# A change to a kernel

A Trainium2 kernel in raw Bass. Each change is traced through the code before it is run; then its result is given, and at the end why.

## The inputs

From the reference program:

~~~python
D_MODEL = 1024
BATCH = 1
SEQ = 256
DEPTH = 1
CONV_WIDTH = 512
CONV_K = 3
N_HEADS = 8
HEAD_DIM = 64
V_DIM = 2 * HEAD_DIM
ATTN_QK = N_HEADS * 2 * HEAD_DIM
ATTN_V = N_HEADS * V_DIM
Q_BLOCK = 128
N_BUCKETS = 32
MAX_DISTANCE = 128
N_EXPERTS = 32
TOP_K = 4
D_EXPERT = D_MODEL
SWIGLU_ALPHA = 1.702
SWIGLU_LIMIT = 7.0
MOE_BLOCK = 256
D_IN = 3 * CONV_WIDTH + 2 * ATTN_QK + ATTN_V + 2 * D_MODEL
EPS = 1e-6
kernel_name = "hybrid_conv_diffattn_moe_adaln_block"
_drawn_inputs = setup_inputs
def setup_inputs(seed: int = 0) -> dict:
    key = jax.random.key(seed)
    ks = jax.random.split(key, 32)
    f32 = jnp.float32
    L = DEPTH
    def nrm(k, shape, scale):
        return jax.random.normal(k, shape, f32) * scale
    return {
        'x': nrm(ks[0], (BATCH, SEQ, D_MODEL), 1.0),
        'c': nrm(ks[1], (BATCH, D_MODEL), 1.0),
        'w_ada': nrm(ks[2], (L, D_MODEL, 6 * D_MODEL), 0.5 * D_MODEL ** -0.5),
        'b_ada': nrm(ks[3], (L, 6 * D_MODEL), 0.02),
        'norm1_g': 1.0 + nrm(ks[4], (L, D_MODEL), 0.02),
        'norm2_g': 1.0 + nrm(ks[5], (L, D_MODEL), 0.02),
        'w_in': nrm(ks[6], (L, D_MODEL, D_IN), D_MODEL ** -0.5),
        'conv_w': nrm(ks[7], (L, CONV_K, CONV_WIDTH), CONV_K ** -0.5),
        'conv_b': nrm(ks[8], (L, CONV_WIDTH), 0.02),
        'w_out_conv': nrm(ks[9], (L, CONV_WIDTH, D_MODEL), CONV_WIDTH ** -0.5),
        'lambda_q1': nrm(ks[10], (L, HEAD_DIM), 0.1),
        'lambda_k1': nrm(ks[11], (L, HEAD_DIM), 0.1),
        'lambda_q2': nrm(ks[12], (L, HEAD_DIM), 0.1),
        'lambda_k2': nrm(ks[13], (L, HEAD_DIM), 0.1),
        'subln_g': 1.0 + nrm(ks[14], (L, V_DIM), 0.02),
        'w_o_attn': nrm(ks[15], (L, ATTN_V, D_MODEL), ATTN_V ** -0.5),
        'w_merge': nrm(ks[16], (L, D_MODEL, D_MODEL), D_MODEL ** -0.5),
        'w_router': nrm(ks[17], (L, D_MODEL, N_EXPERTS), D_MODEL ** -0.5),
        'b_router': nrm(ks[18], (L, N_EXPERTS), 0.01),
        'w_gate_up': nrm(ks[19], (L, N_EXPERTS, D_MODEL, 2 * D_EXPERT), D_MODEL ** -0.5),
        'b_gate_up': nrm(ks[20], (L, N_EXPERTS, 2 * D_EXPERT), 0.02),
        'w_down': nrm(ks[21], (L, N_EXPERTS, D_EXPERT, D_MODEL), D_EXPERT ** -0.5),
        'b_down': nrm(ks[22], (L, N_EXPERTS, D_MODEL), 0.02),
        'rel_bias_table': nrm(ks[23], (N_BUCKETS, N_HEADS), 0.5),
        'normf_g': 1.0 + nrm(ks[24], (D_MODEL,), 0.02),
    }
def setup_inputs(seed=0):
    import zlib
    import numpy as np
    out = dict(_drawn_inputs(seed))
    spreads = {}
    factors = {'norm1_g': 4.313,
     'norm2_g': 27.712,
     'conv_b': 57.152,
     'lambda_q1': 200.0,
     'lambda_q2': 200.0,
     'subln_g': 179.748,
     'b_router': 56.64,
     'b_gate_up': 64.0,
     'b_down': 200.0,
     'normf_g': 24.77,
     'lambda_k2': 6.813,
     'rel_bias_table': 7.046}
    for name, (base, spread) in spreads.items():
        noise = np.random.default_rng([zlib.crc32(name.encode()), seed]).standard_normal(out[name].shape)
        drawn = base * np.exp(spread * noise) if base else spread * noise
        out[name] = __import__('jax').numpy.asarray(drawn.astype(out[name].dtype))
    for name, factor in factors.items():
        out[name] = (out[name] * factor).astype(out[name].dtype)
    return out
~~~

## The kernel

This version passes the check below. Parts that the changes do not touch are left out, as marked.

~~~python
import math
from contextlib import ExitStack
import numpy as np
import concourse.bass as bass
from concourse import mybir
F32 = mybir.dt.float32
F32R = mybir.dt.float32r
I32 = mybir.dt.int32
ALU = mybir.AluOpType
ACT = mybir.ActivationFunctionType
AX = mybir.AxisListType.X
P = 128
D = 1024
S = 256
KD = D // P
# ... lines 16 to 23 left out
E = 32
TOPK = 4
F = 1024
CAP = 64
# ... lines 28 to 33 left out
SLOT = 2048
NSLOT = 6
UP_SLOTS = 4
TWICE = 4
ROUNDS = -(-S // CAP)
CATCH_UP = 8
LAST_PARTS = [(0, 0), (1, 0), (0, 1), (1, 1)]
# ... lines 41 to 47 stand in the diff
NSMALL = 1300
Q0, K0, V0, Q1, K1, V1, CB, CC, CU, GA0, GA1, GB0, GB1, OC0, OC1, WO0, WO1, MG0, MG1 = range(19)
PANEL_COL = {CB: 0, CC: 512, CU: 1024, Q0: 1536, Q1: 2048, K0: 2560, K1: 3072, V0: 3584, V1: 4096,
             GA0: 4608, GA1: 5120, GB0: 5632, GB1: 6144}
CHUNKS = [(p, j) for j in range(2) for p in (Q0, K0, V0)]
CHUNKS += [(p, j) for p in range(Q1, 19) for j in range(1 if p in (OC0, OC1) else 2)]
CHUNK_NO = {pj: n for n, pj in enumerate(CHUNKS)}
LAST_CHUNK = {p: CHUNK_NO[(p, 0 if p in (OC0, OC1) else 1)] for p in range(19)}
ADA_FROM = 3
STREAM = [("w", n) for n in range(ADA_FROM)]
_ada = [("ada", b, k) for b in (1, 2) for k in range(KD)]
# ... lines 59 to 62 left out
STAGE, WIDE, WIDE_UNTIL = 3, 5, 16
# ... lines 64 to 75 left out
STAGE_ORDER = sorted(range(STAGE), key=lambda b: _last[b])
STAGE_LAST = [STREAM[_last[b]][1] for b in STAGE_ORDER]
AFTER = {7: [("att", 0)], 8: [("att", 1)], 9: [("att", 2)], 10: [("att", 3)], 11: [("att", 4)], 12: [("att", 5)],
         13: [("att", 6)], 14: [("att", 7)], 15: [("att", 8)], 16: [("att", 9)], 17: [("att", 10)],
# ... lines 80 to 86 stand in the diff
    def value(self):
        return self.n if self.base is None else self.base + self.n
    def done(self, ins):
        self.n += 1
        return ins.then_inc(self.sem, 1)
    def wait(self):
        self.eng.wait_ge(self.sem, self.value())
def dap(ap, offset, dims):
    return bass.AP(tensor=ap.tensor, offset=ap.offset + offset, ap=dims)
def backward(ap, blocks):
    dims = [list(ap.ap[0])]
    if blocks > T:
        dims.append([T * P, blocks // T])
    return bass.AP(tensor=ap.tensor, offset=ap.offset + P - 1, ap=dims + [[P, T], [-1, P]])
def block_kernel(nc, x, c, w_ada, b_ada, norm1_g, norm2_g, w_in, conv_w, conv_b, w_out_conv,
                 lambda_q1, lambda_k1, lambda_q2, lambda_k2, subln_g, w_o_attn, w_merge,
                 w_router, b_router, w_gate_up, b_gate_up, w_down, b_down, rel_bias_table, normf_g,
                 consts, buckets, out):
    with ExitStack() as ctx:
        base = [(nc.sbuf_base + 31) // 32 * 32]
        def region(cols):
            cols = -(-cols // 8) * 8
            base[0] += 4 * cols
            return base[0] - 4 * cols
        def at(name, offset, cols, dt=F32):
            return nc.alloc_sbuf_tensor_at(name, [P, cols], dt, offset=offset)
        def sb(name, cols):
            return at(name, region(cols), cols)
        def sem(name):
            return ctx.enter_context(nc.semaphore(name))
        x_sb = sb("x_sb", T * D)[:, :].rearrange("p (t n) -> p t n", t=T)
        o_xn = region(2048)
# ... lines 119 to 121 left out
        o_q = region(2048)
        r_q = at("r_q", o_q, 2048)
        o_k = region(2048)
        r_k = at("r_k", o_k, 2048)
        r_v = sb("r_v", 2048)
        o_gb = region(2048)
        r_gb = at("r_gb", o_gb, 2048)
# ... lines 129 to 132 left out
        o_bias, o_conv, o_bp, o_gate = region(2048), region(2048), region(2048), region(4096)
        in_order = [region(SLOT) for _ in range(STAGE)]
        o_stage = [in_order[STAGE_ORDER.index(b)] for b in range(STAGE)]
        o_oh, o_ol = region(2048), region(2048)
        o_w = [region(SLOT) for _ in range(4)]
        o_hh, o_hl = region(2048), region(2048)
        assert base[0] <= nc.sbuf_usable_end
        r_bias = at("r_bias", o_bias, 2048)
        r_gate = at("r_gate", o_gate, 4096)
        r_conv = at("r_conv", o_conv, 2048)
        stage = [at(f"stage{n}", o, SLOT) for n, o in enumerate([*o_stage, o_gate, o_gate + 8192])]
        w_hi = [at(f"w_hi{n}", o_w[2 * n], SLOT, F32R)[:, :].rearrange("p (k n) -> p k n", k=4) for n in range(2)]
        w_lo = [at(f"w_lo{n}", o_w[2 * n + 1], SLOT, F32R)[:, :].rearrange("p (k n) -> p k n", k=4) for n in range(2)]
        x_hi = at("x_hi", o_hh, 2048, F32R)[:, :].rearrange("p (k n) -> p k n", k=KD)
        x_lo = at("x_lo", o_hl, 2048, F32R)[:, :].rearrange("p (k n) -> p k n", k=KD)
        o_hi = at("o_hi", o_oh, 2048, F32R)[:, :].rearrange("p (k n) -> p k n", k=KD)
        o_lo = at("o_lo", o_ol, 2048, F32R)[:, :].rearrange("p (k n) -> p k n", k=KD)
        b_parts = at("b_parts", o_bp, 2048, F32R)
        b_hi = b_parts[:, 0:1024].rearrange("p (k n) -> p k n", k=KC)
        b_lo = b_parts[:, 1024:2048].rearrange("p (k n) -> p k n", k=KC)
# ... lines 153 to 160 stand in the diff
        mT = r_q[:, :].rearrange("p (k n) -> p k n", k=KD)
        h_sb = r_q[:, :].rearrange("p (k n) -> p k n", k=KD)
        kT = r_k[:, :].rearrange("p (k n) -> p k n", k=H)
        x1T = r_v[:, :].rearrange("p (k n) -> p k n", k=KD)
# ... lines 165 to 167 left out
        ga = r_gate[:, 0:2048].rearrange("p (k n) -> p k n", k=KD)
        gb = r_gate[:, 2048:4096].rearrange("p (k n) -> p k n", k=KD)
        bada = r_bada[:, :].rearrange("p (b n) -> p b n", b=4)
        mod_q = [r_work[:, 512 * q:512 * q + 512] for q in range(2)]
        mod = [*mod_q, *(bada[:, b, :] for b in range(1, 4))]
# ... lines 173 to 179 left out
        cs32 = r_cu[:, 1288:1544].rearrange("p (k n) -> p k n", k=KD)
# ... lines 181 to 192 left out
        g_rows = r_cu[:, 512:1024]
# ... lines 194 to 199 left out
        ident = cst[:, C_ID:C_ID + 128]
        tri = cst[:, C_TRI:C_TRI + 128]
        ones = cst[:, C_ONE:C_ONE + 128]
# ... lines 203 to 214 left out
        a1 = piece(KD)
        a2 = piece(KD)
        wr = piece(KD * E).rearrange("p (k n) -> p k n", k=KD)
        g2n = piece(KD)
        wra = piece(KD * E).rearrange("p (k n) -> p k n", k=KD)
# ... lines 220 to 238 left out
        ntop = piece(T)
        wsum = piece(T)
        cntm = piece(1)
        over = piece(4)
# ... lines 243 to 249 stand in the diff
        stage_landed = [sem(f"stage{n}_landed") for n in range(WIDE)]
        slot_landed = [sem(f"slot{n}_landed") for n in range(NSLOT + TWICE)]
        ada_used, up_used, down_used = sem("ada_used"), sem("up_used"), sem("down_used")
        x_landed, rows_landed, ada_b_landed = sem("x_landed"), sem("rows_landed"), sem("ada_b_landed")
# ... lines 254 to 256 left out
        wr_landed, late_landed, nf_landed = sem("wr_landed"), sem("late_landed"), sem("nf_landed")
# ... lines 258 to 280 left out
        logits_done, lg_ready, ex_ready, mask_ready, pos_done, comb_ready, routed = (
            sem("logits_done"), sem("lg_ready"), sem("ex_ready"), sem("mask_ready"), sem("pos_done"),
            sem("comb_ready"), sem("routed"))
# ... lines 284 to 297 left out
        def slot(j, parity):
            return NSLOT + j if j < TWICE and parity else j
        def wait_slot(eng, j, m, parity):
            eng.wait_ge(slot_landed[slot(j, parity)], 16 * m + 16 if j < TWICE else 16 * (2 * m + parity) + 16)
# ... lines 302 to 307 left out
        def wait_front_used(eng, what):
            if what[0] == "ada":
                eng.wait_ge(ada_used, KD * what[1] + what[2] + 1)
# ... lines 311 to 321 left out
        def front_source(what, half=0):
            if what[0] == "ada":
                _, b, k = what
                return w_ada[0, P * k:P * k + P, SLOT * b:SLOT * b + SLOT]
            p, j = CHUNKS[what[1]]
            if what[1] < 2:
                first = win[:, 2 * what[1] + half, PANEL_COL[Q0]:PANEL_COL[Q0] + 512]
                return dap(first, 0, [list(first.ap[0]), [PANEL_COL[K0] - PANEL_COL[Q0], 2], [1, 512]])
# ... lines 330 to 334 left out
            return w[:, 4 * j:4 * j + 4, col:col + 512]
        block = ctx.enter_context(nc.Block())
        @block.sync
        def _(sp):
# ... lines 339 to 349 stand in the diff
            def ada_quarter(q):
                for c in range(2):
                    n = 2 * q + c
                    for j in range(4):
                        row = P * (4 * c + j)
                        src = w_ada[0, row:row + P, 0:SLOT].rearrange("p (g q n) -> p g q n", g=2, q=4)[:, :, q, :]
                        dst = ada_first[n][:, 512 * j:512 * j + 512].rearrange("p (g n) -> p g n", g=2)
                        sp.dma_start(dst, src).then_inc(first_landed[n], 16)
                    if n == 0:
                        sp.wait_ge(bada_cleared, 2)
                        for qq in range(2):
                            sp.dma_start(mod_q[qq][0:1, :].rearrange("p (g n) -> p g n", g=2),
                                         dap(b_ada, 256 * qq, [[0, 1], [1024, 2], [1, 256]])).then_inc(ada_b_landed, 16)
                    if n == 1:
                        for i, v in enumerate((lambda_q1, lambda_k1, lambda_q2, lambda_k2)):
                            sp.dma_start(lam_rows[:, i, :], v).then_inc(lam_landed, 16)
            def ada_half():
                for c in range(4):
                    n = 4 + c
                    if n >= 5:
                        sp.wait_ge(ada_used, n - 4)
                    for j in range(2):
                        row = P * (2 * c + j)
                        src = w_ada[0, row:row + P, 0:SLOT].rearrange("p (g h n) -> p g h n", g=2, h=2)[:, :, 1, :]
                        dst = ada_first[n][:, 1024 * j:1024 * j + 1024].rearrange("p (g n) -> p g n", g=2)
                        sp.dma_start(dst, src).then_inc(first_landed[n], 16)
                    if n == 4:
                        for g in range(2):
                            sp.dma_start(bada[32 * g:32 * g + 1, 1, :],
                                         dap(b_ada, 1024 * g + 512, [[0, 1], [1, 512]])).then_inc(ada_h_landed, 16)
            ada_quarter(0)
            for n, what in enumerate(STREAM):
                if what == ("w", 1):
                    ada_quarter(1)
                    sp.dma_start(table, rel_bias_table).then_inc(bias_in, 16)
                    sp.dma_start(hot, buckets).then_inc(bias_in, 16)
# ... lines 386 to 388 left out
                if BEFORE[n] is not None:
                    wait_front_used(sp, STREAM[BEFORE[n]])
                if what[0] == "ada":
                    dst = buf[:, :]
                elif what[1] < 2:
                    dst = buf[:, 1024:2048].rearrange("p (q n) -> p q n", q=2)
                    sp.dma_start(buf[:, 0:1024].rearrange("p (q n) -> p q n", q=2),
                                 front_source(what)).then_inc(landed, 16)
                else:
# ... lines 398 to 432 stand in the diff
                        sp.wait_ge(up_used, UP_SLOTS * i + (j + 1))
                    else:
                        sp.wait_ge(down_used, 2 * i + (j - UP_SLOTS + 1))
# ... lines 436 to 458 stand in the diff
                sp.wait_ge(y_out, n + 1)
                sp.dma_start(out_dram[t, :, cols], x_sb[:, t, cols]).then_inc(stored, 16)
            sp.wait_ge(stored, 16 * 2 * T)
        @block.gpsimd
        def _(pool):
            own = Steps(pool, pool_step)
            def root(dst, src, n, t=0):
                w = slice(t, t + src.shape[1])
                own.done(nc.gpsimd.tensor_scalar(padded[:, w], src, 1.0 / n, EPS, ALU.mult, ALU.add))
                own.wait()
                return nc.gpsimd.tensor_tensor(dst, padded[:, w], minus_half[:, w], ALU.pow)
            def root_of_halves(t):
                own.done(nc.gpsimd.tensor_tensor(stat[:, 4 + t:5 + t], stat[:, 4 + t:5 + t], stat[:, 6 + t:7 + t],
                                                 ALU.add))
                own.wait()
# ... lines 474 to 476 left out
            own.done(nc.gpsimd.memset(minus_half, -0.5))
# ... lines 478 to 499 left out
        def _(pe):
            pe.wait_ge(rows_landed, 16 * 6)
            pe.transpose(ps[:, 7, 0:NVEC], rows, ident[0:NVEC, 0:NVEC]).then_inc(vec_turned, 1)
# ... lines 503 to 513 left out
            def lam_column():
                pe.wait_ge(lam_out, 1)
                pe.matmul(ps[:, 7, 16:17], ones[0:1, :], lam_s[:, 4:5], start=True, stop=True).then_inc(lam_ready, 1)
            def ada_chunk(b, k):
# ... lines 518 to 521 left out
                for g in range(4):
                    m = pe.matmul(ps[32 * g:32 * g + 32, 6, :], cs32[:, k, :], buf[:, 512 * g:512 * g + 512],
                                  start=(k == 0), stop=(k == KD - 1))
                m.then_inc(ada_used, 1)
            def ada_quarter_chunk(q, c):
                if c == 0 and q == 0:
                    pe.wait_ge(c_ready, 1)
                elif c == 0:
# ... lines 530 to 538 left out
                pe.wait_ge(first_landed[4 + c], 32)
                for r in range(4):
                    m = pe.matmul(ps[32 * r:32 * r + 32, 6, :], cs32[:, 2 * c + r // 2, :],
                                  ada_first[4 + c][:, 512 * r:512 * r + 512], start=(c == 0), stop=(c == 3))
                m.then_inc(ada_used, 1)
# ... lines 544 to 550 stand in the diff
                        m = pe.matmul(ps[:, 7, 2 * j:2 * j + 2], row, pair_sum, start=True, stop=True)
                    else:
                        m = pe.transpose(ps[:, 7, j * P:j * P + P], pick, ident)
                m.then_inc(mod_turned, 1)
# ... lines 555 to 560 left out
            def product_pass(n, step):
# ... lines 562 to 567 left out
                elif step == 1:
# ... lines 569 to 588 left out
            def product(n):
# ... lines 590 to 605 left out
                for h in range(2):
# ... lines 607 to 626 left out
                    for group in groups:
                        for i, (out_ap, lhs, rhs) in enumerate(group):
                            first = group is groups[0] and j == 0 and i == 0
                            last = group is groups[-1] and ends and i == len(group) - 1
# ... lines 631 to 636 left out
            def attention(n):
                if n < H:
# ... lines 639 to 647 left out
                    for m in range(2):
                        q, k = qT[HD * m:HD * m + HD, n, :], kT[HD * m:HD * m + HD, n, :]
                        pe.matmul(ps[:, 2 + m, 0:P], q[:, 0:P], k[:, 0:P], start=True, stop=True)
                        mm = pe.matmul(ps[:, 2 + m, P:P + S], q[:, P:S], k, start=True, stop=True)
                    mm.then_inc(scores_done, 1)
                if 1 <= n <= H:
# ... lines 654 to 656 left out
                    for j in range(3):
                        mm = pe.transpose(ps[:, 4, j * P:j * P + P], attn[:, j * P:j * P + P], ident)
                    mm.then_inc(attn_turned, 1)
# ... lines 660 to 671 left out
                if 3 <= n <= H + 2:
# ... lines 673 to 676 left out
                    for t in range(T):
                        mm = pe.transpose(ps[:, 7, t * P:t * P + P], o_n[:, t, :], ident)
                    mm.then_inc(o_turned, 1)
            def mod_step(n):
# ... lines 681 to 692 left out
                for half in range(2):
                    r = 32 * (g + half)
                    mm = pe.matmul(ps[:, 6 + half, :], ones[r:r + 1, :], mod[b][r:r + 1, :], start=True, stop=True)
                mm.then_inc(gate_rows, 1)
            def turn_x1(half, t):
# ... lines 698 to 704 stand in the diff
                    pe.wait_ge(x1T_dve, 1)
                else:
                    pe.wait_ge(x1T_ready, 2 * half + t + 1)
                for k in range(4 * half, 4 * half + 4):
                    mm = pe.matmul(ps[:, 6 + t, 0:E], x1T[:, k, t * P:t * P + P], wra[:, k, :],
                                   start=(k == 0), stop=(k == KD - 1))
                if half:
                    mm.then_inc(logits_done, 1)
            for n in range(len(CHUNKS)):
# ... lines 714 to 730 left out
                elif n in (1, 3):
# ... lines 732 to 740 left out
                if n == ROUTER_BIAS:
                    pe.wait_ge(wra_ready, 1)
                    pe.wait_ge(gates_ready, 2)
                    pe.matmul(ps[:, 7, 0:E], ones, wsh, start=True, stop=True).then_inc(bias_r_done, 1)
# ... lines 745 to 758 left out
            def gate_up_bias(i):
                pe.wait_ge(gu_free, i + 1)
                pe.wait_ge(sel_ready, i + 1)
                for g in range(2):
                    for j in range(2):
                        rows_of = slice(64 * g + 32 * j, 64 * g + 32 * j + 32)
                        pe.matmul(ps[CAP * g:CAP * g + CAP, j, :], sel[rows_of], bgu[rows_of, :],
# ... lines 766 to 771 left out
            pe.matmul(ps[:, 2, E:2 * E], ones, mask[:, 0, :], start=True, stop=False)
            pe.matmul(ps[:, 2, E:2 * E], tri, mask[:, 1, :], start=False, stop=True).then_inc(pos_done, 1)
            pe.matmul(ps[:, 3, 0:E], ones, mask[:, 0, :], start=True, stop=False)
            pe.matmul(ps[:, 3, 0:E], ones, mask[:, 1, :], start=False, stop=True).then_inc(pos_done, 1)
            def gather():
                for t in range(T):
                    for half in range(2):
                        mm = pe.matmul(ps[CAP * half:CAP * half + CAP, 2, :], g_hot[:, t, :],
                                       x_sb[:, t, 512 * half:512 * half + 512], start=(t == 0), stop=(t == T - 1))
                mm.then_inc(gathered, 1)
# ... lines 782 to 788 stand in the diff
            gather()
            start_sum(1, 1)
            turn_gathered(0)
            pe.wait_ge(comb_ready, 2)
            pe.wait_ge(routed, 1)
            for t in range(T):
                mm = pe.transpose(ps[0:E, 3, S + t * P:S + t * P + P], comb[:, t, :], ident)
            mm.then_inc(comb_turned, 1)
# ... lines 797 to 804 left out
            final = pe.value_load(last_pair[0:1, 0:1], min_val=E // 2 - 1, max_val=ROUNDS * E // 2 - 1)
            def pair(m, last):
                for p in range(2):
                    i = 2 * m + p
                    pe.wait_ge(xg_ready, 2 * i + 1)
                    for k in range(KD):
                        if k == 2:
                            pe.wait_ge(xg_ready, 2 * i + 2)
                        if k == 2 and p == 1:
                            pe.wait_ge(wp_ready, i + 1)
# ... lines 815 to 822 stand in the diff
                                col = 2048 * (k % 2) + 1024 * g + 512 * j
                                mm = pe.matmul(ps[CAP * g:CAP * g + CAP, j, :], xg[:, 2 * (k % 4) + k // 4, :],
                                               buf[:, col:col + 512], start=False, stop=(k == KD - 1))
                        if k % 2 == 1:
                            mm.then_inc(up_used, 1)
                    if p == 0:
                        scatter(m)
                    if last and p == 1:
# ... lines 831 to 844 left out
                    for q in range(4):
                        mm = pe.transpose(ps[:, 3, q * P:q * P + P], act_sb[:, q * P:q * P + P], ident)
                    mm.then_inc(act_turned, 1)
                    if not (last and p == 1):
                        turn_gathered(i + 1)
                    pe.wait_ge(aT_ready, i + 1)
                    for q in range(F // P):
# ... lines 852 to 855 left out
                        for half in range(2):
                            col = 1024 * ch + 512 * half
                            mm = pe.matmul(ps[CAP * half:CAP * half + CAP, 3, :], aT[:, ch, CAP * g:CAP * g + CAP],
                                           expert[n][:, col:col + 512], start=(q == 0), stop=(q == F // P - 1))
                        if ch == 3:
                            mm.then_inc(down_used, 1)
# ... lines 862 to 870 left out
        def _(act):
            own = Steps(act, act_step)
            act.dma_start(rows[V_C:V_C + KD, :], c[0].rearrange("(k n) -> k n", n=P)).then_inc(rows_landed, 16)
            act.dma_start(rows[V_G1:V_G1 + KD, :], norm1_g[0].rearrange("(k n) -> k n", n=P)).then_inc(rows_landed, 16)
# ... lines 875 to 878 left out
            for t in range(T):
                act.wait_ge(x_landed, 16 * T)
                act.activation(xn[:, t, :], x_sb[:, t, :], ACT.Square, accum_out=stat[:, t:t + 1]).then_inc(sumsq, 1)
            act.wait_ge(vec_ready, 1)
            act.activation(csig, vecT[:, V_C:V_C + KD], ACT.Sigmoid).then_inc(csig_ready, 1)
# ... lines 884 to 897 left out
            def split(n):
# ... lines 899 to 901 left out
                src = front_chunk(STREAM.index(("w", n)))[0][:, :].rearrange("p (k n) -> p k n", k=4)
                act.activation(w_hi[n % 2], src, ACT.Copy).then_inc(hi_ready, 1)
            def evacuate(p, h):
                src = ps[:, panel_bank(p, h), :]
# ... lines 906 to 928 left out
            def attention(n):
# ... lines 930 to 942 left out
                if 2 <= n <= H + 1:
                    act.wait_ge(pv_done, n - 1)
                    for t in range(T):
                        ins = own.done(act.activation(junk[:, 0:P], ps[:, 5, t * P:t * P + P], ACT.Square,
                                                      accum_out=oss[:, t:t + 1]))
                        own.wait()
# ... lines 949 to 955 left out
            for n, (p, j) in enumerate(CHUNKS):
# ... lines 957 to 965 left out
                    h_parts()
                if n == 3:
                    for g in range(4):
                        act.dma_start(bada[32 * g:32 * g + 1, 2:4, :],
# ... lines 970 to 979 stand in the diff
                    act.wait_ge(ada_used, 5)
                    act.dma_start(bias_t, dap(scratch, 0, [[1, P], [384, H], [1, S]])).then_inc(bias_back, 16)
                for kind, step in AFTER.get(n, []):
                    if kind == "att":
# ... lines 984 to 988 left out
                if n == LATE_LOADS:
                    act.wait_ge(ada_used, 3 * KD)
# ... lines 991 to 1000 left out
            act.activation(scrap[:, 0:1], ones[:, 0:1], ACT.Exp)
            for half in range(2):
                for t in range(T):
# ... lines 1004 to 1006 left out
                    act.activation(junk2, x_sb[:, t, 512 * half:512 * half + 512], ACT.Square,
# ... lines 1008 to 1016 left out
            def read_gathered(i):
                act.wait_ge(gathered, i + 1)
                act.activation(g_rows, ps[:, 2, :], ACT.Copy).then_inc(gathered_read, 1)
            read_gathered(0)
            act.dma_start(nfb, dap(normf_g, 0, [[0, P], [1, D]])).then_inc(nf_landed, 16)
            act.wait_ge(routed, 1)
            final = act.value_load(last_pair[0:1, 0:1], min_val=E // 2 - 1, max_val=ROUNDS * E // 2 - 1)
# ... lines 1024 to 1042 left out
        def _(v):
# ... lines 1044 to 1050 left out
            own.wait()
            v.tensor_copy(cs32, csig.unsqueeze(2).broadcast_to([P, KD, 32])).then_inc(c_ready, 1)
            v.wait_ge(r_x_ready, 1)
            for t in range(T):
                normalise(xn[:, t, :], x_sb[:, t, :], stat[:, 2 + t:3 + t]).then_inc(xn_ready, 1)
# ... lines 1056 to 1058 left out
            own.wait()
            v.tensor_reduce(lam_s[:, 0:2], lam[:, :, 0, :], AX, ALU.add).then_inc(lam_exp, 1)
# ... lines 1061 to 1065 left out
            def bias_and_lam():
                v.wait_ge(lam_exp, 2)
                own.done(v.tensor_tensor(lam_s[:, 4:5], lam_s[:, 3:4], lam_s[:, 2:3], ALU.subtract))
                own.wait()
                v.tensor_scalar(lam_s[:, 4:5], lam_s[:, 4:5], -LAM_INIT, None, ALU.add).then_inc(lam_out, 1)
# ... lines 1071 to 1074 left out
            def mod_rows(b):
                v.wait_ge(ada_used, (2, 4, KD, 2 * KD, 3 * KD)[b])
# ... lines 1077 to 1079 left out
                v.tensor_tensor(mod[b], ps[:, 6, :], mod[b], ALU.add).then_inc(mod_ready, 1)
            def mod_cols(b):
                v.wait_ge(mod_turned, b + 1)
                if b < 2:
                    dst = modT[:, 0:16].rearrange("p (g q j) -> p g q j", g=2, q=4)[:, :, b, :]
                    src = ps[:, 7, 0:4].rearrange("p (g j) -> p g j", g=2)
                elif b == 2:
                    dst = modT[:, 0:16].rearrange("p (g h j) -> p g h j", g=2, h=2)[:, :, 1, :]
                    src = ps[:, 7, 0:8].rearrange("p (j g) -> p g j", g=2)
                else:
                    dst = modT[:, 16 * (b - 2):16 * (b - 1)].rearrange("p (g j) -> p g j", g=4)
                    src = ps[:, 7, :].rearrange("p (j g r) -> p g j r", j=4, r=32)[:, :, :, 0]
                v.tensor_copy(dst, src).then_inc(modT_ready, 1)
            def scale1(b):
                v.wait_ge(modT_ready, b + 1)
                ks = K_OF[b]
                v.scalar_tensor_tensor(out=a1[:, ks], in0=modT[:, M_SC1 + ks.start:M_SC1 + ks.stop], scalar=1.0,
                                       in1=vecT[:, V_G1 + ks.start:V_G1 + ks.stop],
                                       op0=ALU.add, op1=ALU.mult).then_inc(a1_ready, 1)
                v.wait_ge(a1_ready, b + 1)
            def h_parts(b):
# ... lines 1101 to 1110 left out
                own.wait()
                v.wait_ge(h_hi_ready, b + 1 if b < 2 else 4)
                v.tensor_tensor(x_lo[:, ks, :], h_sb[:, ks, :], x_hi[:, ks, :], ALU.subtract).then_inc(h_lo_ready, 1)
            def split(n):
                v.wait_ge(hi_ready, n + 1)
                src = front_chunk(STREAM.index(("w", n)))[0][:, :].rearrange("p (k n) -> p k n", k=4)
                v.tensor_tensor(w_lo[n % 2], src, w_hi[n % 2], ALU.subtract).then_inc(lo_ready, 1)
            def attention(n, between):
                if n < H:
# ... lines 1120 to 1128 left out
                    own.wait()
# ... lines 1130 to 1140 left out
                if n < H:
                    v.wait_ge(exp_done, n + 1)
                    own.done(v.reciprocal(inv, sums))
                    own.wait()
                    own.done(v.tensor_scalar(inv[:, 1:4:2], inv[:, 1:4:2], nlam, None, ALU.mult))
                    own.wait()
# ... lines 1147 to 1150 left out
                    own.wait()
                    if n >= 1:
                        v.wait_ge(attn_turned, n)
                    for b in range(2):
                        ins = v.scalar_tensor_tensor(out=attn[:, segs[b]], in0=logit[:, 0, segs[b]],
# ... lines 1156 to 1172 left out
            def router_weights():
                v.wait_ge(modT_ready, 5)
                v.wait_ge(wr_landed, 48)
                own.done(v.scalar_tensor_tensor(out=a2, in0=modT[:, M_SC2:M_SC2 + KD], scalar=1.0,
                                                in1=g2n, op0=ALU.add, op1=ALU.mult))
                own.wait()
                own.done(v.tensor_tensor(wra, wr, modT[:, M_SH2:M_SH2 + KD].unsqueeze(2).broadcast_to([P, KD, E]),
                                         ALU.mult))
                own.wait()
                own.done(v.tensor_reduce(wsh, wra.rearrange("p k n -> p n k"), AX, ALU.add))
                own.wait()
                v.tensor_tensor(wra, wr, a2.unsqueeze(2).broadcast_to([P, KD, E]), ALU.mult).then_inc(wra_ready, 1)
# ... lines 1185 to 1192 left out
            def conv_tap(j):
                wait_evacuated(v, CU, 0)
                wait_evacuated(v, CU, 1)
                own.wait()
# ... lines 1197 to 1210 left out
            def merge_b(p, h):
# ... lines 1212 to 1216 left out
                v.tensor_tensor(mT[:, 2 * q:2 * q + 2, :], mT[:, 2 * q:2 * q + 2, :], g, ALU.add).then_inc(m_ready, 1)
# ... lines 1218 to 1221 left out
            def residual(half, t):
# ... lines 1223 to 1228 left out
                v.tensor_tensor(x_sb[:, t, cols], x_sb[:, t, cols], tmp, ALU.add).then_inc(x1_ready, 1)
# ... lines 1230 to 1235 left out
            for n, (p, j) in enumerate(CHUNKS):
# ... lines 1237 to 1274 left out
                if n == CONV_TAPS[-1]:
                    own.wait()
# ... lines 1277 to 1283 left out
                if n == ROUTER_BIAS + 1:
                    v.wait_ge(bias_r_done, 1)
                    v.tensor_tensor(brb, brb, ps[:, 7, 0:E], ALU.add).then_inc(bias_r_ready, 1)
# ... lines 1287 to 1290 left out
            def select(e):
                src = quad[:, bass.ds(e, 1)] if not isinstance(e, int) else quad[:, e:e + 1]
                v.tensor_copy(sel, src.broadcast_to([P, CAP])).then_inc(sel_ready, 1)
            select(0)
            v.tensor_copy(scrap[:, 1:2], ones[:, 0:1]).then_inc(gu_free, 1)
# ... lines 1296 to 1303 left out
            own.wait()
            for t in range(T):
                own.done(v.max(top[:, t, :], lg[t][:, 0:E]))
            own.wait()
            own.done(v.tensor_copy(rep[:, :, 0:TOPK], top[:, :, 0:TOPK]))
            v.tensor_scalar(ntop, top[:, :, 0], -1.0, None, ALU.mult).then_inc(lg_ready, 1)
            own.wait()
            for t in range(T):
                own.done(v.match_replace(left[:, t, :], rep[:, t, :], lg[t], -TAKEN))
            own.wait()
# ... lines 1314 to 1318 left out
            own.wait()
            own.done(v.tensor_reduce(wsum, ex, AX, ALU.add))
            own.wait()
            own.done(v.reciprocal(wsum, wsum))
            own.wait()
# ... lines 1324 to 1326 left out
            own.done(v.scalar_tensor_tensor(out=posm, in0=ps[:, 2, 0:2 * E].rearrange("p (t n) -> p t n", t=T),
                                            scalar=1.0, in1=mask, op0=ALU.add, op1=ALU.mult))
            own.wait()
# ... lines 1330 to 1334 left out
            def tokens_in():
# ... lines 1336 to 1338 left out
                src = ps[:, 2, :].rearrange("p (q h n) -> p q h n", q=4, h=2)
                for qs in (slice(0, 2), slice(2, 4)):
                    own.done(v.tensor_tensor(dst[:, qs], src[:, qs], per_chunk(a2, qs), ALU.mult))
                    own.wait()
                    v.tensor_tensor(dst[:, qs], dst[:, qs], per_chunk(modT[:, M_SH2:M_SH2 + KD], qs),
                                    ALU.add).then_inc(xg_ready, 1)
            gather_hot(0)
            v.wait_ge(pos_done, 2)
            own.done(v.tensor_reduce(cntm, ps[:, 3, 0:E], AX, ALU.max))
            own.wait()
            own.done(v.tensor_scalar(over[:, 0:ROUNDS - 1], thr, cntm, None, ALU.is_lt))
            own.wait()
            own.done(v.tensor_reduce(last_f, over[:, 0:ROUNDS - 1], AX, ALU.add))
# ... lines 1352 to 1358 stand in the diff
            v.wait_ge(zeroed, 2)
            v.tensor_copy(st[0:E, :], ps[0:E, 3, S:2 * S]).then_inc(st_ready, 1)
            own.wait()
            final = v.value_load(last_pair[0:1, 0:1], min_val=E // 2 - 1, max_val=ROUNDS * E // 2 - 1)
            def ready(m, p, last):
                i = 2 * m + p
                e, e_next = (2 * m + p) % E, (2 * m + p + 1) % E
                if not (last and p == 1):
# ... lines 1367 to 1376 left out
                own.done(v.tensor_scalar(posm[:, :, bass.ds(e, 1)], posm[:, :, bass.ds(e, 1)], float(-CAP), None,
                                         ALU.add))
            ready(0, 0, False)
            before, per_pair = own.n, 2 * 4
            def pair(m, last):
                for p in range(2):
# ... lines 1383 to 1386 left out
                    v.wait_ge(up_used, UP_SLOTS * (i + 1))
# ... lines 1388 to 1395 left out
                    own.wait()
# ... lines 1397 to 1405 left out
                    for half in range(2):
                        rows_in = slice(CAP * half, CAP * half + CAP)
                        ins = v.tensor_tensor(y2[CAP * p:CAP * p + CAP, 512 * half:512 * half + 512],
# ... lines 1409 to 1462 left out
~~~

## The check

Each version is built for the chip and then run in the instruction-level simulator with its race detector on. The run must end, and the outputs must be finite and agree with the reference within bounds. A version can fail by a data race, a semaphore race, a deadlock, NaN or inf, wrong values, a read of memory that it has not written, or a refusal by the build. The simulator fills memory that was never written with NaN and refuses most reads of bytes that still belong to an earlier tile.

## Change 1, to the kernel above

~~~diff
--- before.py
+++ after.py
@@ -41,7 +41,7 @@
 V_G1, V_CB, V_CW, V_SUB, V_C = 0, 8, 12, 24, 25
 NVEC = 33
 K_OF = [slice(0, 2), slice(2, 4), slice(4, 8)]
-PAIRS = [slice(2 * P * (k // 2) + k % 2, 2 * P * (k // 2) + 2 * P, 2) for k in range(4)]
+FOURS = [slice(k, 4 * P, 4) for k in range(4)]
 M_SH1, M_SC1, M_SH2, M_SC2 = 0, 8, 24, 32
 C_ID, C_TRI, C_ONE, C_IOTA, C_THR, C_PAIR, C_FOUR, C_QUAD = 0, 128, 256, 384, 448, 452, 454, 455
 NCONST = 455 + 32
@@ -80,7 +80,8 @@
          19: [("modt", 0)], 20: [("modt", 1)], 21: [("modt", 2)], 22: [("modt", 3)]}
 LATE_LOADS = 20
 CONV_TAPS, CONV_HI, CONV_LO, ROUTER_WEIGHTS, ROUTER_BIAS, BDOWN_SCALED = (18, 19, 20), 23, 24, 23, 25, 27
-EARLY = {11: 0, 28: 1, 33: 2}
+EARLY = {11: 2, 28: 0, 33: 1}
+REST = [6, 3, 4, 5, 7, 8, 9]
 class Steps:
     def __init__(self, eng, sem):
         self.eng, self.sem, self.n, self.base = eng, sem, 0, None
@@ -153,8 +154,10 @@
         r_bada = at("r_bada", o_bp, 2048)
         ada_first = [at(f"ada_first{n}", o, SLOT)
                      for n, o in enumerate([o_oh, o_ol, o_k, o_gb, o_bias, o_oh, o_ol, o_k])]
-        order = [o_xn, o_bias, o_bp, o_oh, o_q, o_gate + 8192, in_order[1], o_w[0], o_w[2], o_hh]
-        expert = [at(f"expert{n}", o, 2 * SLOT) for n, o in enumerate(order)]
+        order = [o_bias, o_bp, o_xn, o_q, o_gate + 8192, in_order[1], o_oh, o_w[0], o_w[2], o_hh]
+        blocks = [at(f"expert{n}", order[2 * n], 4 * SLOT) for n in range(len(order) // 2)]
+        expert = [blocks[n // 2][:, 2 * SLOT * (n % 2):2 * SLOT * (n % 2) + 2 * SLOT] for n in range(len(order))]
+        assert all(order[n + 1] == order[n] + 8 * SLOT for n in range(0, len(order), 2))
         xn = r_xn[:, :].rearrange("p (t n) -> p t n", t=T)
         hT = r_ht[:, :].rearrange("p (k n) -> p k n", k=KD)
         qT = r_q[:, :].rearrange("p (k n) -> p k n", k=H)
@@ -243,7 +246,7 @@
         last_f = piece(1)
         scrap = piece(3)
         junk2 = r_cu[:, 0:512]
-        last_pair = at("last_pair", region(8), 1, I32)
+        last_pair = at("last_pair", region(8), 2, I32)
         ps = ctx.enter_context(nc.psum_tensor("ps", [P, 8, 512], F32))
         scratch = nc.dram_tensor("bias_rows", (H, 384), F32, kind="Internal").ap()
         first_landed = [sem(f"first{n}_landed") for n in range(KD)]
@@ -339,11 +342,18 @@
             def load_slot(j, e, parity):
                 n = slot(j, parity)
                 if j < UP_SLOTS:
-                    src = w_gate_up[0, e, 2 * P * j:2 * P * j + 2 * P, :].rearrange("(p k) n -> p (k n)", k=2)
+                    d = 4 * P * (j // 2)
+                    src = w_gate_up[0, e, d:d + 4 * P, :].rearrange("(p h k) n -> p h (k n)", h=2, k=2)[:, j % 2, :]
                 else:
                     d = (j - UP_SLOTS) * 4 * P
                     src = w_down[0, e, d:d + 4 * P, :].rearrange("(p k) n -> p (k n)", k=4)
                 sp.dma_start(expert[n][:, :], src).then_inc(slot_landed[n], 16)
+            def load_block(b, e, parity):
+                d = 4 * P * b
+                src = w_gate_up[0, e, d:d + 4 * P, :].rearrange("(p k) n -> p (k n)", k=4)
+                for part in range(2):
+                    n, rows_of = slot(2 * b + part, parity), slice(64 * part, 64 * part + 64)
+                    sp.dma_start(blocks[slot(2 * b, parity) // 2][rows_of, :], src[rows_of]).then_inc(slot_landed[n], 16)
             for t in range(T):
                 sp.dma_start(x_sb[:, t, :], x_dram[t]).then_inc(x_landed, 16)
             sp.dma_start(cst[:, :], consts).then_inc(rows_landed, 16)
@@ -398,35 +408,36 @@
                     dst = buf[:, :].rearrange("p (k n) -> p k n", k=4)
                 sp.dma_start(dst, front_source(what, 1)).then_inc(landed, 16)
                 early = EARLY.get(what[1]) if what[0] == "w" else None
-                if early == 0:
+                if early == 2:
                     sp.wait_ge(x_turned, 1)
                     sp.wait_ge(h_hi_ready, 4)
                     sp.wait_ge(h_lo_ready, 3)
-                elif early == 1:
+                elif early == 0:
                     sp.wait_ge(scores_read, H)
                     sp.wait_ge(conv_lo, 1)
-                elif early == 2:
+                elif early == 1:
                     wait_product(sp, OC1, 1)
                     wait_evacuated(sp, OC1, 1)
                 if early is not None:
                     load_slot(early, 0, 0)
-            for j in range(len(EARLY), NSLOT + TWICE):
-                if j == 3:
+            for n in REST:
+                if n == 6:
                     wait_product(sp, WO1, 1)
-                elif j == 4:
+                elif n == 3:
                     sp.wait_ge(m_lo, 4)
-                elif j == 5:
+                elif n == 4:
                     sp.wait_ge(m_ready, 4)
                     sp.wait_ge(lo_ready, STAGE_LAST[0] + 1)
-                elif j == 6:
+                elif n == 5:
                     sp.wait_ge(lo_ready, STAGE_LAST[2] + 1)
-                elif j == 7:
+                elif n == 7:
                     sp.wait_ge(half_done, 2 * (len(CHUNKS) - 1))
                 else:
                     wait_product(sp, MG1, 1)
-                load_slot(j % NSLOT, j // NSLOT, j // NSLOT)
+                load_slot(n % NSLOT, n // NSLOT, n // NSLOT)
             sp.wait_ge(routed, 1)
             final = sp.value_load(last_pair[0:1, 0:1], min_val=E // 2 - 1, max_val=ROUNDS * E // 2 - 1)
+            ahead_of_final = sp.value_load(last_pair[0:1, 1:2], min_val=E // 2 - 2, max_val=ROUNDS * E // 2 - 2)
             def rest_of_next(i, parity):
                 for j in range(TWICE, NSLOT):
                     if j < UP_SLOTS:
@@ -436,23 +447,33 @@
                     load_slot(j, (i + 1) % E, 1 - parity)
             def first_of_second(i, parity):
                 some_of_second(i, parity, 0, TWICE)
+            def blocks_of_second(i, parity):
+                for b in range(2):
+                    sp.wait_ge(up_used, UP_SLOTS * i + 2 * b + 2)
+                    load_block(b, (i + 2) % E, parity)
             def some_of_second(i, parity, first, end):
                 for j in range(first, end):
                     sp.wait_ge(up_used, UP_SLOTS * i + (j + 1))
                     load_slot(j, (i + 2) % E, parity)
-            with sp.Fori(0, CATCH_UP) as m:
+            for p in range(2):
+                first_of_second(p, p)
+                rest_of_next(p, p)
+            with sp.Fori(1, CATCH_UP) as m:
                 for p in range(2):
-                    first_of_second(2 * m + p, p)
+                    blocks_of_second(2 * m + p, p)
                     rest_of_next(2 * m + p, p)
             for n in range(TWICE):
                 i, ahead = 2 * CATCH_UP + n, TWICE - n
                 some_of_second(i, n % 2, 0, ahead)
                 rest_of_next(i, n % 2)
                 some_of_second(i, n % 2, ahead, TWICE)
-            with sp.Fori(CATCH_UP + TWICE // 2, final) as m:
+            with sp.Fori(CATCH_UP + TWICE // 2, ahead_of_final) as m:
                 for p in range(2):
                     rest_of_next(2 * m + p, p)
-                    first_of_second(2 * m + p, p)
+                    blocks_of_second(2 * m + p, p)
+            for p in range(2):
+                rest_of_next(2 * ahead_of_final + p, p)
+                first_of_second(2 * ahead_of_final + p, p)
             rest_of_next(2 * final, 0)
             for n in range(2 * T):
                 t, cols = n // 2, slice(512 * (n % 2), 512 * (n % 2) + 512)
@@ -544,7 +565,7 @@
             def mod_turn(b):
                 for j in range(4):
                     row = mod[b][:, j * P:j * P + P]
-                    pick = mod[b][:, PAIRS[j]]
+                    pick = mod[b][:, FOURS[j]]
                     if b < 2:
                         m = pe.matmul(ps[:, 7, j:j + 1], row, four_sum, start=True, stop=True)
                     elif b == 2:
@@ -698,7 +719,7 @@
                 pe.wait_ge(x1_ready, 2 * half + t + 1)
                 for k in range(4):
                     mm = pe.transpose(ps[:, 2 + 2 * t + half, k * P:k * P + P],
-                                      x_sb[:, t, 512 * half:512 * half + 512][:, PAIRS[k]], ident)
+                                      x_sb[:, t, 512 * half:512 * half + 512][:, FOURS[k]], ident)
                 mm.then_inc(x1_turned, 1)
             def route(half, t):
                 if half and t:
@@ -782,7 +803,7 @@
             def turn_gathered(i):
                 pe.wait_ge(gathered_read, i + 1)
                 for q in range(4):
-                    mm = pe.transpose(ps[:, 2, q * P:q * P + P], g_rows[:, PAIRS[q]], ident)
+                    mm = pe.transpose(ps[:, 2, q * P:q * P + P], g_rows[:, FOURS[q]], ident)
                 mm.then_inc(gather_done, 1)
             start_sum(1, 0)
             pe.wait_ge(hot_ready, 1)
@@ -815,8 +836,10 @@
                             for t in range(T):
                                 mm = pe.transpose(ps[:, 2, t * P:t * P + P], wp[:, t, :], ident)
                             mm.then_inc(wp_turned, 1)
-                        if k % 2 == 0:
+                        if k % 4 == 0 or last and k % 2 == 0:
                             wait_slot(pe, k // 2, m, p)
+                        if k % 4 == 0 and not last:
+                            wait_slot(pe, k // 2 + 1, m, p)
                         buf = expert[slot(k // 2, p)]
                         for j in range(2):
                             for g in range(2):
@@ -970,10 +993,10 @@
                                       dap(b_ada, SLOT + 512 * g,
                                           [[0, 1], [SLOT, 2], [1, 512]])).then_inc(ada_rest_landed, 16)
                 if n == 5:
-                    act.dma_start(wr.rearrange("p (h s) n -> p h (s n)", s=2),
-                              w_router[0].rearrange("(h p s) n -> p h (s n)", p=P, s=2)).then_inc(wr_landed, 16)
-                    act.dma_start(g2n.rearrange("p (h s) -> p h s", s=2),
-                              dap(norm2_g, 0, [[2, P], [2 * P, KD // 2], [1, 2]])).then_inc(wr_landed, 16)
+                    act.dma_start(wr.rearrange("p (h s) n -> p h (s n)", s=4),
+                              w_router[0].rearrange("(h p s) n -> p h (s n)", p=P, s=4)).then_inc(wr_landed, 16)
+                    act.dma_start(g2n.rearrange("p (h s) -> p h s", s=4),
+                              dap(norm2_g, 0, [[4, P], [4 * P, KD // 4], [1, 4]])).then_inc(wr_landed, 16)
                     act.dma_start(brb, dap(b_router, 0, [[0, P], [1, E]])).then_inc(wr_landed, 16)
                 if n == BIAS_AFTER:
                     act.wait_ge(bias_out, 16)
@@ -1352,7 +1375,12 @@
             own.wait()
             own.done(v.tensor_scalar(last_f, last_f, float(E // 2), float(E // 2 - 1), ALU.mult, ALU.add))
             own.wait()
-            v.tensor_copy(last_pair[0:1, :], last_f[0:1, :]).then_inc(routed, 1)
+            own.done(v.tensor_scalar(over[:, 0:1], last_f, -1.0, None, ALU.add))
+            own.wait()
+            own.done(v.tensor_copy(last_pair[0:1, 0:1], last_f[0:1, :]))
+            own.done(v.tensor_copy(last_pair[0:1, 1:2], over[0:1, 0:1]))
+            own.wait()
+            v.tensor_copy(scrap[:, 2:3], ones[:, 0:1]).then_inc(routed, 1)
             v.wait_ge(gather_done, 1)
             tokens_in()
             v.wait_ge(comb_turned, 1)
~~~

### Trace

1. The diff in order:
- `PAIRS` becomes `FOURS`, stride 4 over 512 columns.
- `EARLY` is remapped and `REST` added.
- `order` is permuted; five `blocks` of 4*SLOT columns are made and `expert` becomes halves of them; an assert is added.
- `last_pair` gets 2 columns.
- `load_slot` gets new gate/up rows; `load_block` is new.
- The prelude loads are renumbered.
- `ahead_of_final` and `blocks_of_second` are added, and the SP loops are split.
- `mod_turn`, `turn_x1` and `turn_gathered` use `FOURS`.
- PE slot waits are merged for pairs that are not last.
- `wr` and `g2n` are loaded with s=4.
- DVE writes two integers, then signals `routed` from a copy into `scrap[:, 2:3]`.

2. Layout. A 2048-column region is 8192 bytes and 8*SLOT is 16384.
- `o_bias, o_conv, o_bp` are consecutive, so slots 0 and 1 adjoin.
- `o_gate` has 4096 columns, so `in_order[0]` is o_gate+16384 and `in_order[1]` is o_gate+24576, exactly (o_gate+8192)+16384.
- `o_oh, o_ol, o_w[0]` and `o_w[2], o_w[3], o_hh` adjoin likewise.
- `o_xn` to `o_q` depends on lines 119-121, which are left out. Old slot 0 was 16384 bytes at `o_xn` beside old slot 4 at `o_q`, which fits one region between. No SBUF grows: `region(8)` already holds two integers.

3. Do the prelude loads overwrite live data under the new numbers?
- Chunk 11 now loads slot 2 at `o_xn`, with the x_turned/h_hi/h_lo waits that old slot 0 had.
- Chunk 28 loads slot 0 at `o_bias`, with scores_read and conv_lo, as old slot 1 had.
- Chunk 33 loads slot 1 at `o_bp`, with the OC1 waits of old slot 2.
- In `REST`, 6 is `o_oh` (product WO1), 3 is `o_q` (m_lo), 4 is `o_gate + 8192` (m_ready, lo_ready), 5 is `in_order[1]`, and 7, 8 and 9 keep both address and wait.
Each address keeps its guard, and the guards stay in the same order on SP. `load_slot(n % 6, n // 6, n // 6)` gives n=6 → (0,1,1) → slot 6. All ten slots load once: 2, 0, 1, then the seven.

4. Weight rows. `load_slot` j with h=j%2 puts row 512*(j//2)+4p+2h+k at partition p, column 2048k. `load_block` puts row 512b+4p+k at block column 2048k; block columns 0:4096 are slot 2b and 4096:8192 are slot 2b+1, the same map. PE at k uses slot k//2 and column 2048*(k%2), hence row 512*(k//4)+4p+k%4. For k=6: slot 3, column 0, row 512+4p+2.

5. Do the activations agree? `turn_gathered` takes `g_rows[:, FOURS[q]]`, columns 4p+q of each half, landing in chunk (q, half). `xg[:, 2*(k%4)+k//4, :]` is q=k%4, half=k//4: row 512*(k//4)+4p+k%4, a match. The last index for q=3 is 511, in bounds, 128 elements.
- `modT` for b=3,4 stores chunk 4g+j from group g, column 4p+j. M_SH2=24 is b=3, g=2,3; M_SC2=32 is b=4, g=0,1. Both match.
- For b<3 the printed matmuls take `row`, so `pick` does not matter.
- `wr` puts row 512h+4p+s in chunk 4h+s. `g2n` steps 4, 512 and 1: the same. `x1T` chunk 4*half+k uses `FOURS[k]`: the same.
The gate part of b=3 goes through `mod[b]` rows in `mod_step`, not through permuted columns. `w_down` keeps its own layout. `wr_landed` still totals 48.

6. `load_block` writes all of slots 2b and 2b+1 by partition halves, one semaphore each. Can PE read a half that has not landed? For a pair that is not last, k=0 waits for slots 0 and 1, and k=4 for slots 2 and 3, through `wait_slot(pe, k // 2 + 1, m, p)`. Parity 1 uses slot(0,1)=6 → block 3 and slot(2,1)=8 → block 4, the buffers PE names.

7. Can it overwrite something still being read? `up_used` rises after k=1,3,5,7. Block 0 waits for 4i+2, after k=3; block 1 for 4i+4, after k=7. For i=2: 10 and 12. For a split reload, slot 0 waits for 4i+1. At that point PE has already waited for both slot semaphores at k=0, so both older half-partition DMAs have landed, and k=2,3 read only slot 1. Since a later DMA on a slot semaphore is issued only after PE met the earlier count, two transfers never share an open count, the hazard the Trainium skill's DMA page describes for a shared semaphore.

8. Who loads the last pair, where PE waits per slot? With final=15, ahead is 14.
- SP's first trip loads experts 2,3 by `load_slot`; Fori(1,8) loads pairs 2..8 by blocks.
- i=16..19 load 18..21 by slots; Fori(10,14) loads pairs 11..14 by blocks.
- The peeled pair 14 loads 30,31 by `load_slot`. Pair 15 is the last and has plain slot loads, so k=0 waiting for slot 0 alone suffices.
- `rest_of_next(30, 0)` loads expert 31's down slots.
With final=63, ahead=62 and the loop is 10..61: the same shape. Counts: pair m needs 16m+16 in each slot semaphore, and every slot gets one 16 per pair from either kind of load. PE's calls to `pair` are left out; `last` can only be the pair at `final` by the `if not (last and p == 1)` use.

9. Deadlock from the earlier wait on slot 1 or 3? Expert i's slots 0-3 are requested after progress of expert i-2 only. At i=19, SP runs slot 0, then `rest_of_next(19)` on down_used 39 and 40, then slots 1-3 for 21. PE finishes 19 without these. No cycle.

10. `routed`. `last_f` is final and waited for; `over[:, 0:1]` gets last_f-1 after the reduce that read `over` is complete. `own.wait()` precedes the two integer copies, and another `own.wait()` precedes the signalling copy, so both integers have landed before any `value_load`. Bounds are 14..62 for ahead, consistent. `before = own.n` is taken later, so the three extra steps are counted. DVE reads `last_pair` itself after that wait.

11. Does writing `scrap[:, 2:3]` collide? `scrap` is `piece(3)`, in bounds. The printed users are ACT on column 0 and DVE on column 1. Another user of column 2 could exist only in lines left out, and cannot be settled here. Source `ones` is a constant that landed long before.

12. Legality: `blocks[..][rows_of, :]` starts at partition 0 or 64, 64 partitions, contiguous 32 KiB rows; HWDGE spreads 64 over 16 engines with few descriptors. Stride-4 fp32 PE reads only cost speed. `expert` as a slice still accepts `[:, col:col + 512]`.

13. The riskiest new access is PE's k=0 read of a block written in partition halves. It closes with the second `wait_slot` for pairs not last and by peeling `ahead_of_final` for the last pair. The permutation is consistent in all five places. Residual doubt sits in unseen uses of `scrap[:, 2:3]`. The forecast is a pass.

Verdict before the run: it passes the check (chance of passing: 85 in 100).

### Result

The version passed the check. It also gave the right result on a Trainium2 chip.

## Why change 1 passed

A near version read memory that it had not written, or went out of bounds:

~~~text
RuntimeError: Attempt to read data for sbuf tensor expert0_86 (id: 43) accessed memory that's potentially conflicting with
  - block0_96 (line 113, 
~~~

From that version to this one:

~~~diff
--- before.py
+++ after.py
@@ -156,6 +156,6 @@
                      for n, o in enumerate([o_oh, o_ol, o_k, o_gb, o_bias, o_oh, o_ol, o_k])]
         order = [o_bias, o_bp, o_xn, o_q, o_gate + 8192, in_order[1], o_oh, o_w[0], o_w[2], o_hh]
-        expert = [at(f"expert{n}", o, 2 * SLOT) for n, o in enumerate(order)]
-        blocks = [at(f"block{n}", order[2 * n], 4 * SLOT) for n in range(len(order) // 2)]
+        blocks = [at(f"expert{n}", order[2 * n], 4 * SLOT) for n in range(len(order) // 2)]
+        expert = [blocks[n // 2][:, 2 * SLOT * (n % 2):2 * SLOT * (n % 2) + 2 * SLOT] for n in range(len(order))]
         assert all(order[n + 1] == order[n] + 8 * SLOT for n in range(0, len(order), 2))
         xn = r_xn[:, :].rearrange("p (t n) -> p t n", t=T)
~~~

The place most likely to break is the memory that two loaders and one reader share under different names. `load_block` writes 4*SLOT columns across two slots through `blocks`. `load_slot` writes one slot through `expert[n]`, and PE reads `expert[slot(k // 2, p)]`. What keeps this right is `expert = [blocks[n // 2][:, 2 * SLOT * (n % 2):...]`: both names are views of one tensor per pair of slots, and the assert checks that the two addresses adjoin.

The near version had the same addresses but allocated `expert{n}` and `block{n}` as separate tensors. Its message refuses a read of `expert0` as "potentially conflicting with" `block0`: the bytes then belonged to the block tensor. The rule, that most reads must go through the tensor that owns the bytes, comes from the message and the stated check. The reader is likely PE's up-projection matmul; the message does not print it.

The other risks also close. PE waits for both slots at `k % 4 == 0` when the pair is not last, because each half-partition transfer signals a different slot. The last pair is loaded by plain `first_of_second` through the peeled `ahead_of_final`. The stride-4 row map is the same in the weights, `g_rows`, `x_sb`, the `modT` columns that use it, `wr` and `g2n`.

The trace in hindsight. Steps 4 to 8 carried the forecast: the row map, the double slot wait and the peeled last pair, and the counts recompute. Step 2 checked that the addresses adjoin and step 12 that a slice can be indexed, but neither asked whether `expert` and `blocks` are one tensor, which is the ownership point the near version failed on. Step 13 ranked the half-partition read as riskiest and missed this. One clause of step 8 is too wide: "each slot semaphore" needing 16m+16, with one 16 per pair, holds for the gate/up slots only. The down slots 4 and 5 are loaded twice per pair, and `wait_slot` asks 16 * (2 * m + parity) + 16 of them; the change leaves those counts alone. Step 2 rested on left-out lines for `o_xn` to `o_q`, step 8 for PE's calls of `pair`, step 11 for `scrap[:, 2:3]`. The build and the run passing settle the first through the assert, and give no sign of trouble for the others.

To carry over. When a change makes wider and narrower accesses share the same SBUF bytes, check besides the addresses that every name is a view of one allocated tensor, since this simulator can refuse a read through one tensor of bytes that belong to another tensor placed over it. Overlap alone is not the fault: the passing kernel also places `expert` storage over regions such as `o_q`, and loads it there before PE reads it.
